# Rework of the start phase: input loads, sums of squares, modulation rows and the scale/shift of both streams are interleaved in a new order

A Trainium2 kernel in Tile, reviewed for correctness before it was run.

## The reference

~~~python
import jax, jax.numpy as jnp
from jax import lax
import numpy as np
D_MODEL = 1024
BATCH = 1
SEQ = 1024
DEPTH = 2
CTX_LEN = 256
GRID_W = 64
N_EVEN = (DEPTH + 1) // 2
N_ODD = DEPTH // 2
RET_HEADS = 4
RET_DK = 128
RET_DV = 128
RET_CHUNK = 128
ATT_HEADS = 4
ATT_KV_HEADS = 2
ATT_HD = 128
Q_BLOCK = 128
ROPE_BASE = 10000.0
CM_WIDTH = 1024
CM_GROUPS = 8
CM_GROUP_DIM = CM_WIDTH // CM_GROUPS
CM_CHUNK = 128
FF_HIDDEN = 4 * D_MODEL
EPS = 1e-6
AB_SIZES = (RET_HEADS * RET_DK, RET_HEADS * RET_DK, RET_HEADS * RET_DV, RET_HEADS * RET_DV,
            ATT_HEADS * ATT_HD, ATT_KV_HEADS * ATT_HD, ATT_KV_HEADS * ATT_HD)
AB_IN_W = sum(AB_SIZES)
AB_OUT_W = RET_HEADS * RET_DV + ATT_HEADS * ATT_HD
kernel_name = 'hybrid_retention_gqa_chunkmlp_dit'
def rms_norm(x, g):
    xf = x.astype(jnp.float32)
    y = xf * lax.rsqrt(jnp.mean(xf * xf, axis=-1, keepdims=True) + EPS)
    return (y * g.astype(jnp.float32)).astype(x.dtype)
def modulate(h, shift, scale):
    return h * (1.0 + scale) + shift
def grid_rope(L, hd):
    rows = L // GRID_W
    row = jnp.repeat(jnp.arange(rows, dtype=jnp.float32), GRID_W)
    col = jnp.tile(jnp.arange(GRID_W, dtype=jnp.float32), rows)
    n_freq = hd // 4
    inv = ROPE_BASE ** (-jnp.arange(n_freq, dtype=jnp.float32) / n_freq)
    ang = jnp.concatenate([row[:, None] * inv[None, :], col[:, None] * inv[None, :]], axis=-1)
    return jnp.cos(ang), jnp.sin(ang)
def apply_rope(x, cos, sin):
    half = x.shape[-1] // 2
    x1, x2 = x[..., :half], x[..., half:]
    cs, sn = cos[None, :, None, :], sin[None, :, None, :]
    out = jnp.concatenate([x1 * cs - x2 * sn, x1 * sn + x2 * cs], axis=-1)
    return out.astype(x.dtype)
def split_heads(t, n, d):
    return t.reshape(t.shape[0], t.shape[1], n, d)
def split_ab(p):
    out, start = [], 0
    for s in AB_SIZES:
        out.append(p[..., start:start + s])
        start += s
    return out
def retention_chunkwise(q, k, v, log_gamma, state0):
    B, L, H, dk = q.shape
    dv = v.shape[-1]
    C = RET_CHUNK
    N = L // C
    qc = q.reshape(B, N, C, H, dk)
    kc = k.reshape(B, N, C, H, dk)
    vc = v.reshape(B, N, C, H, dv)
    pos = jnp.arange(C, dtype=jnp.float32)
    rel = pos[:, None] - pos[None, :]
    decay = jnp.where((rel >= 0)[None], jnp.exp(jnp.maximum(rel, 0.0)[None] * log_gamma[:, None, None]), 0.0)
    scores = jnp.einsum('bnihd,bnjhd->bnhij', qc, kc) * decay
    intra = jnp.einsum('bnhij,bnjhe->bnihe', scores, vc)
    k_decay = jnp.exp((C - 1.0 - pos)[:, None] * log_gamma[None, :])
    q_decay = jnp.exp((pos + 1.0)[:, None] * log_gamma[None, :])
    chunk_decay = jnp.exp(C * log_gamma)[None, :, None, None]
    chunk_kv = jnp.einsum('bnjhd,jh,bnjhe->nbhde', kc, k_decay, vc)
    def step(state, kv_n):
        return chunk_decay * state + kv_n, state
    state_final, state_prev = lax.scan(step, state0, chunk_kv)
    cross = jnp.einsum('bnihd,nbhde->bnihe', qc, state_prev) * q_decay[None, None, :, :, None]
    return (intra + cross).reshape(B, L, H, dv), state_final
def retention_out(o, g):
    B, L, H, dv = o.shape
    of = o.astype(jnp.float32)
    mu = jnp.mean(of, axis=-1, keepdims=True)
    var = jnp.mean(jnp.square(of - mu), axis=-1, keepdims=True)
    y = ((of - mu) * lax.rsqrt(var + EPS)).reshape(B, L, H * dv)
    return y.astype(g.dtype) * jax.nn.silu(g)
def block_attention(q, k, v):
    B, Lq, H, hd = q.shape
    KV = k.shape[2]
    G = H // KV
    nb = Lq // Q_BLOCK
    scale = hd ** -0.5
    qb = q.reshape(B, nb, Q_BLOCK, KV, G, hd).transpose(1, 0, 2, 3, 4, 5)
    def one_block(qi):
        s = jnp.einsum('bqkgd,bskd->bkgqs', qi, k).astype(jnp.float32) * scale
        p = jax.nn.softmax(s, axis=-1)
        return jnp.einsum('bkgqs,bskd->bqkgd', p.astype(v.dtype), v)
    o = lax.map(one_block, qb)
    return o.transpose(1, 0, 2, 3, 4, 5).reshape(B, Lq, H * hd)
def mix_ab(h_lat, h_ctx, w_in, w_out, ret_decay, q_g, k_g):
    B, L, _ = h_lat.shape
    cos_r, sin_r = grid_rope(L, RET_DK)
    cos_a, sin_a = grid_rope(L, ATT_HD)
    lat = split_ab(h_lat @ w_in)
    ctx = split_ab(h_ctx @ w_in)
    flip = lambda t: jnp.flip(t, axis=1)
    rq_l = apply_rope(split_heads(lat[0], RET_HEADS, RET_DK), cos_r, sin_r)
    rk_l = apply_rope(split_heads(lat[1], RET_HEADS, RET_DK), cos_r, sin_r) * (RET_DK ** -0.5)
    rv_l = split_heads(lat[2], RET_HEADS, RET_DV)
    rq_c = split_heads(ctx[0], RET_HEADS, RET_DK)
    rk_c = split_heads(ctx[1], RET_HEADS, RET_DK) * (RET_DK ** -0.5)
    rv_c = split_heads(ctx[2], RET_HEADS, RET_DV)
    log_gamma = jax.nn.log_sigmoid(ret_decay.astype(jnp.float32))
    zero = jnp.zeros((B, RET_HEADS, RET_DK, RET_DV), jnp.float32)
    oc_f, st_f = retention_chunkwise(rq_c, rk_c, rv_c, log_gamma[0], zero)
    ol_f, _ = retention_chunkwise(rq_l, rk_l, rv_l, log_gamma[0], st_f)
    oc_b, st_b = retention_chunkwise(flip(rq_c), flip(rk_c), flip(rv_c), log_gamma[1], zero)
    ol_b, _ = retention_chunkwise(flip(rq_l), flip(rk_l), flip(rv_l), log_gamma[1], st_b)
    ret_l = retention_out(ol_f + flip(ol_b), lat[3])
    ret_c = retention_out(oc_f + flip(oc_b), ctx[3])
    aq_l = apply_rope(rms_norm(split_heads(lat[4], ATT_HEADS, ATT_HD), q_g), cos_a, sin_a)
    ak_l = apply_rope(rms_norm(split_heads(lat[5], ATT_KV_HEADS, ATT_HD), k_g), cos_a, sin_a)
    av_l = split_heads(lat[6], ATT_KV_HEADS, ATT_HD)
    aq_c = rms_norm(split_heads(ctx[4], ATT_HEADS, ATT_HD), q_g)
    ak_c = rms_norm(split_heads(ctx[5], ATT_KV_HEADS, ATT_HD), k_g)
    av_c = split_heads(ctx[6], ATT_KV_HEADS, ATT_HD)
    att_l = block_attention(aq_l, jnp.concatenate([ak_c, ak_l], axis=1), jnp.concatenate([av_c, av_l], axis=1))
    att_c = block_attention(aq_c, ak_c, av_c)
    out_l = jnp.concatenate([ret_l, att_l], axis=-1) @ w_out
    out_c = jnp.concatenate([ret_c, att_c], axis=-1) @ w_out
    return out_l, out_c
def mix_chunk_mlp(h, w_in, v_g, w_s, b_s, w_out):
    B, L, _ = h.shape
    z = jax.nn.gelu(h @ w_in)
    u, v = z[..., :CM_WIDTH], z[..., CM_WIDTH:]
    v = rms_norm(v, v_g)
    vc = v.reshape(B, L // CM_CHUNK, CM_CHUNK, CM_GROUPS, CM_GROUP_DIM)
    sv = jnp.einsum('gpq,bnqgd->bnpgd', w_s, vc) + b_s.T[None, None, :, :, None]
    return (u * sv.reshape(B, L, CM_WIDTH)) @ w_out
def sq_relu_mlp(h, w1, w2):
    return jnp.square(jax.nn.relu(h @ w1)) @ w2
def setup_inputs(seed: int = 0) -> dict:
    key = jax.random.key(seed)
    ks = jax.random.split(key, 24)
    f32 = jnp.float32
    def nrm(k, shape, scale):
        return jax.random.normal(k, shape, f32) * scale
    def gain(k, shape):
        return 1.0 + 0.01 * jax.random.normal(k, shape, f32)
    base = 1.0 - 2.0 ** (-5.0 - jnp.arange(RET_HEADS, dtype=f32))
    logit = jnp.log(base) - jnp.log1p(-base)
    ret_decay = logit[None, None, :] + 0.05 * jax.random.normal(ks[10], (N_EVEN, 2, RET_HEADS), f32)
    return {
        'x': nrm(ks[0], (BATCH, SEQ, D_MODEL), 1.0),
        'c': nrm(ks[1], (BATCH, D_MODEL), 1.0),
        'ctx': nrm(ks[2], (BATCH, CTX_LEN, D_MODEL), 1.0),
        'c_ctx': nrm(ks[3], (D_MODEL,), 1.0),
        'mod_w': nrm(ks[4], (DEPTH, D_MODEL, 6 * D_MODEL), D_MODEL ** -0.5),
        'mod_b': nrm(ks[5], (DEPTH, 6 * D_MODEL), 0.01),
        'norm1_g': gain(ks[6], (DEPTH, D_MODEL)),
        'norm2_g': gain(ks[7], (DEPTH, D_MODEL)),
        'ab_w_in': nrm(ks[8], (N_EVEN, D_MODEL, AB_IN_W), D_MODEL ** -0.5),
        'ab_w_out': nrm(ks[9], (N_EVEN, AB_OUT_W, D_MODEL), AB_OUT_W ** -0.5),
        'ret_decay': ret_decay,
        'att_q_norm_g': gain(ks[11], (N_EVEN, ATT_HD)),
        'att_k_norm_g': gain(ks[12], (N_EVEN, ATT_HD)),
        'cm_w_in': nrm(ks[13], (N_ODD, D_MODEL, 2 * CM_WIDTH), D_MODEL ** -0.5),
        'cm_v_norm_g': gain(ks[14], (N_ODD, CM_WIDTH)),
        'cm_w_s': nrm(ks[15], (N_ODD, CM_GROUPS, CM_CHUNK, CM_CHUNK), CM_CHUNK ** -0.5),
        'cm_b_s': gain(ks[16], (N_ODD, CM_GROUPS, CM_CHUNK)),
        'cm_w_out': nrm(ks[17], (N_ODD, CM_WIDTH, D_MODEL), CM_WIDTH ** -0.5),
        'ff_w1': nrm(ks[18], (DEPTH, D_MODEL, FF_HIDDEN), D_MODEL ** -0.5),
        'ff_w2': nrm(ks[19], (DEPTH, FF_HIDDEN, D_MODEL), FF_HIDDEN ** -0.5),
    }
def reference(x, c, ctx, c_ctx, mod_w, mod_b, norm1_g, norm2_g, ab_w_in, ab_w_out, ret_decay,
              att_q_norm_g, att_k_norm_g, cm_w_in, cm_v_norm_g, cm_w_s, cm_b_s, cm_w_out, ff_w1, ff_w2):
    silu_c = jax.nn.silu(c)
    silu_cc = jax.nn.silu(c_ctx)
    h_stream = ctx
    for l in range(DEPTH):
        last = l == DEPTH - 1
        is_even = l % 2 == 0
        i = l // 2
        mod_lat = (silu_c @ mod_w[l] + mod_b[l])[:, None, :]
        mod_ctx = silu_cc @ mod_w[l] + mod_b[l]
        sh1, sc1, g1, sh2, sc2, g2 = jnp.split(mod_lat, 6, axis=-1)
        csh1, csc1, cg1, csh2, csc2, cg2 = jnp.split(mod_ctx, 6, axis=-1)
        h_lat = modulate(rms_norm(x, norm1_g[l]), sh1, sc1)
        if is_even or not last:
            h_ctx = modulate(rms_norm(h_stream, norm1_g[l]), csh1, csc1)
        if is_even:
            o_lat, o_ctx = mix_ab(h_lat, h_ctx, ab_w_in[i], ab_w_out[i], ret_decay[i],
                                  att_q_norm_g[i], att_k_norm_g[i])
        else:
            o_lat = mix_chunk_mlp(h_lat, cm_w_in[i], cm_v_norm_g[i], cm_w_s[i], cm_b_s[i], cm_w_out[i])
            if not last:
                o_ctx = mix_chunk_mlp(h_ctx, cm_w_in[i], cm_v_norm_g[i], cm_w_s[i], cm_b_s[i], cm_w_out[i])
        x = x + g1 * o_lat
        x = x + g2 * sq_relu_mlp(modulate(rms_norm(x, norm2_g[l]), sh2, sc2), ff_w1[l], ff_w2[l])
        if not last:
            h_stream = h_stream + cg1 * o_ctx
            h_stream = h_stream + cg2 * sq_relu_mlp(modulate(rms_norm(h_stream, norm2_g[l]), csh2, csc2),
                                                     ff_w1[l], ff_w2[l])
    return x
_drawn_inputs = setup_inputs
def setup_inputs(seed=0):
    import zlib
    import numpy as np
    out = dict(_drawn_inputs(seed))
    spreads = {}
    factors = {'norm1_g': 6.837,
     'norm2_g': 5.456,
     'att_q_norm_g': 8.0,
     'att_k_norm_g': 8.0,
     'cm_v_norm_g': 8.0,
     'cm_b_s': 8.0}
    for name, (base, spread) in spreads.items():
        noise = np.random.default_rng([zlib.crc32(name.encode()), seed]).standard_normal(out[name].shape)
        drawn = base * np.exp(spread * noise) if base else spread * noise
        out[name] = __import__('jax').numpy.asarray(drawn.astype(out[name].dtype))
    for name, factor in factors.items():
        out[name] = (out[name] * factor).astype(out[name].dtype)
    return out
~~~

## The kernel before

This version passed the check below.

Parts that the change does not touch are left out, as marked.

~~~python
import math
from contextlib import ExitStack
import numpy as np
import concourse.bass as bass
import concourse.tile as tile
from concourse import mybir
from concourse.masks import make_identity
F32 = mybir.dt.float32
F32R = mybir.dt.float32r
AF = mybir.ActivationFunctionType
ALU = mybir.AluOpType
AX = mybir.AxisListType
P = 128
D = 1024
KT = D // P
T = 1024
NTT = T // P
TC = 256
H = 512
NH = 4
EPS = 1e-6
SCALE = 128.0 ** -0.5
NHID = 32
NW = 12
NPRO = 8
NMW = 6
WCOL = 2 * H
def hybrid_retention_gqa_chunkmlp_kernel(tc, I, out):
    nc = tc.nc
    PSUM = bass.MemoryType.PSUM
    def open_pool(name, bufs=1, **kw):
        st = ExitStack()
        pool = st.enter_context(tc.tile_pool(name=name, bufs=bufs, **kw))
# ... lines 34 to 36 left out
    sring = [stage.tile([P, WCOL], F32, name=f"st{i}") for i in range(3)]
    snext = [0]
    wpool, close_w = open_pool("wpool")
    wring = [wpool.tile([P, WCOL], F32R, name=f"wr{i}") for i in range(NW)]
# ... lines 41 to 44 left out
    def mm_tile(shape, name):
        if banks:
            return banks[0].tile(shape, F32, tag="b", bufs=8, name=name)
        return psum.tile(shape, F32, tag="mm", bufs=2, name=name)
    def aux_tile(shape, name):
        if banks:
            return banks[0].tile(shape, F32, tag="b", bufs=8, name=name)
        return psum.tile(shape, F32, tag="aux", bufs=4, name=name)
# ... lines 53 to 58 left out
    def mm3(ps, a_hi, a_lo, b_hi, b_lo, first, last, more=False):
        nc.tensor.matmul(ps, lhsT=a_hi, rhs=b_hi, start=first, stop=False, skip_group_check=more)
        nc.tensor.matmul(ps, lhsT=a_hi, rhs=b_lo, start=False, stop=False, skip_group_check=more)
        nc.tensor.matmul(ps, lhsT=a_lo, rhs=b_hi, start=False, stop=last, skip_group_check=more)
    def split(src, hi, lo, eng=nc.vector):
        nc.scalar.copy(hi, src)
        eng.tensor_tensor(lo, src, hi.bitcast(F32), ALU.subtract)
    def load_w(src, name, eng=nc.vector):
        st = st_tile()
        nc.sync.dma_start(st, src)
        hi, lo = w_tile(), w_tile()
        split(st, hi, lo, eng)
        return hi, lo
    ident = const.tile([P, P], F32, name="ident")
    make_identity(nc, ident)
    ones = const.tile([P, 1], F32, name="ones")
    nc.vector.memset(ones, 1.0)
    mhalf = const.tile([P, 8], F32, name="mhalf")
    nc.vector.memset(mhalf, -0.5)
    cc = const.tile([P, KT, 2], F32, name="cc")
    nc.sync.dma_start(cc, I["cc"])
    modb = const.tile([P, 2, 48], F32, name="modb")
    nc.sync.dma_start(modb, I["modb"])
    gains = const.tile([P, 5, KT], F32, name="gains")
    nc.sync.dma_start(gains, I["gains"])
    scc = const.tile([P, KT, 2], F32, name="scc")
    nc.scalar.activation(scc, cc, AF.Silu)
    start, close_start = open_pool("start", side="right")
    startx, close_startx = open_pool("startx", side="right")
    ctx_t = start.tile([P, KT, TC], F32, name="ctx_t")
    x_t = [startx.tile([P, T], F32, tag="x0", bufs=8, name=f"x0_{k}") for k in range(KT)]
    nc.sync.dma_start(ctx_t, I["ctxT"].rearrange("(k p) t -> p k t", p=P))
    sh1 = const.tile([P, 2, KT], F32, name="sh1")
    gs1 = const.tile([P, 2, KT], F32, name="gs1")
    def mod_cols(part, dst):
        rsb = start.tile([2, D], F32, tag="rsb", bufs=1, name=f"rsb{part}")
        nc.scalar.copy(rsb, rows[part])
        mcol = aux_tile([P, 8, 2], f"mcol{part}")
        for j in range(8):
            nc.tensor.transpose(mcol[:, j, :], rsb[:, j * P:(j + 1) * P], ident[:2, :2])
        for s in range(2):
            nc.vector.tensor_tensor(dst[:, s, :], mcol[:, :, s], modb[:, 0, part * 8:part * 8 + 8], ALU.add)
            if part == 1:
                nc.vector.scalar_tensor_tensor(dst[:, s, :], dst[:, s, :], 1.0, gains[:, 0, :], ALU.add, ALU.mult)
    mods = {}
    mpool = []
    def mod_steps(todo):
        for l, part in todo:
            acc = mpool[0].tile([P, D], F32, tag="macc", bufs=1, name=f"macc{l}{part}")
            for k in range(KT):
                st = st_tile()
                nc.sync.dma_start(st, I["mod_w"][l, k * P:(k + 1) * P, part * D:(part + 1) * D])
                if k == 0:
                    nc.vector.tensor_scalar(acc, st, scc[:, k, 0:1], None, ALU.mult)
                else:
                    nc.vector.scalar_tensor_tensor(acc, st, scc[:, k, 0:1], acc, ALU.mult, ALU.add)
                yield 1
            col = const.tile([P, KT], F32, name=f"mcol{l}{part}")
            for hf in range(2):
                tp = aux_tile([P, 4, P], f"mtp{l}{part}{hf}")
                for j in range(4):
                    nc.tensor.transpose(tp[:, j, :], acc[:, (hf * 4 + j) * P:(hf * 4 + j + 1) * P], ident)
                nc.vector.tensor_reduce(col[:, hf * 4:hf * 4 + 4], tp, axis=AX.X, op=ALU.add)
            nc.vector.tensor_tensor(col, col, modb[:, l, part * 8:part * 8 + 8], ALU.add)
            if part in (1, 4):
                gi = l * 2 + (part == 4)
                nc.vector.scalar_tensor_tensor(col, col, 1.0, gains[:, gi, :], ALU.add, ALU.mult)
            mods[(l, part)] = col
            yield 1
    modgen = mod_steps([(0, 2), (0, 3), (0, 4), (0, 5)] + [(1, p) for p in range(6)])
    def mod_run(n):
        for _ in range(n):
            if next(modgen, 0) == 0:
                return
    beside = []
    def tick(n=1):
        for _ in range(n):
            for g in list(beside):
                if next(g, 0) == 0:
                    beside.remove(g)
    def drain(*gens):
# ... lines 140 to 144 left out
    def later(g):
        beside.append(g)
        return g
    def norm_acc(pool, ss, src, first, eng=nc.gpsimd):
        if first:
            nc.scalar.activation(ss, src, AF.Square)
            return
        sq = pool.tile([P, H], F32, tag="t", bufs=4, name="sq")
        sq = sq[:, :src.shape[-1]]
        nc.scalar.activation(sq, src, AF.Square)
        eng.tensor_tensor(ss, ss, sq, ALU.add)
    def norm_rstd(pool, ss, w):
        n = w // P
        pc = aux_tile([P, 8], "nsum")
        for t in range(n):
            nc.tensor.matmul(pc[:, t:t + 1], lhsT=ss[:, t * P:(t + 1) * P], rhs=ones, start=True, stop=True)
        ms = pool.tile([P, 8], F32, tag="ms", bufs=2, name="ms")
        nc.vector.tensor_scalar(ms[:, :n], pc[:, :n], 1.0 / D, EPS, ALU.mult, ALU.add)
        rs = pool.tile([P, 8], F32, tag="rs", bufs=2, name="rs")
        nc.gpsimd.tensor_tensor(rs[:, :n], ms[:, :n], mhalf[:, :n], ALU.pow)
        return rs
    def norm_bc(rs, w):
        pb = aux_tile([P, w], "nbc")
        for t in range(w // P):
            nc.tensor.matmul(pb[:, t * P:(t + 1) * P], lhsT=rs[:, t:t + 1].broadcast_to([P, P]), rhs=ident,
                             start=True, stop=True)
        return pb
    hp_pool, close_hp = open_pool("hp")
    hc = [hp_pool.tile([P, 2, 2, TC], F32R, name=f"hc{j}") for j in range(4)]
    hl = [[hp_pool.tile([P, 2, H], F32R, name=f"h0_{hf}_{k}") for k in range(KT)] for hf in range(2)]
    parts = [([ctx_t[:, k, :] for k in range(KT)], TC, 1,
              [(hc[k // 2][:, k % 2, 0, :], hc[k // 2][:, k % 2, 1, :]) for k in range(KT)])]
    for hf in range(2):
        parts.append(([x_t[k][:, hf * H:(hf + 1) * H] for k in range(KT)], H, 0,
                      [(hl[hf][k][:, 0, :], hl[hf][k][:, 1, :]) for k in range(KT)]))
    def p_weight(gi, j):
        return load_w(I["wg"][gi, 2 * j:2 * j + 2].rearrange("k p n -> p k n"), f"g{gi}_{j}",
                      nc.vector if gi else nc.gpsimd)
    def start_sum(srcs, w, i):
        ss = start.tile([P, T], F32, tag="ssx", bufs=1, name=f"ssx{i}")[:, :w]
        for k in range(KT):
            sq = start.tile([P, T], F32, tag="sqx", bufs=2, name="sqx")[:, :w]
            nc.scalar.activation(sq, srcs[k], AF.Square)
            if k == 1:
                nc.vector.tensor_tensor(ss, sq0, sq, ALU.add)
            elif k > 1:
                nc.vector.tensor_tensor(ss, ss, sq, ALU.add)
            sq0 = sq
        return ss
    rows = [mm_tile([2, D], f"modrow{part}") for part in range(2)]
    mws = [start.tile([P, WCOL], F32, name=f"mw{i}") for i in range(NMW)]
    seq = [(part, k) for part in (1, 0) for k in range(KT)]
    def mod_load(i):
        part, k = seq[i]
        nc.sync.dma_start(mws[i % NMW], I["mod_w"][0, k * P:(k + 1) * P, part * D:(part + 1) * D])
    def mod_mm(i):
        part, k = seq[i]
        for j in range(2):
            nc.tensor.matmul(rows[part][:, j * H:(j + 1) * H], lhsT=scc[:, k, :],
                             rhs=mws[i % NMW][:, j * H:(j + 1) * H], start=(k == 0), stop=(k == KT - 1))
    W0 = []
    for i in range(2 * KT):
        if i >= NMW:
            mod_mm(i - NMW)
        if i < KT:
            nc.sync.dma_start(x_t[i], I["xT"][i * P:(i + 1) * P, :])
        mod_load(i)
        if i == 4:
            pbs = [norm_bc(norm_rstd(start, start_sum(parts[0][0], TC, 0), TC), TC)]
        if i in (8, 10, 12, 14):
            W0.append(p_weight(0, len(W0)))
        if i == 8:
            ss_x = start_sum(x_t, T, 1)
        if i == KT + NMW - 1:
            mod_cols(1, gs1)
            rs_x = norm_rstd(start, ss_x, T)
            for hf in range(2):
                pbs.append(norm_bc(rs_x[:, 4 * hf:4 * hf + 4], H))
    for i in range(2 * KT - NMW, 2 * KT):
        mod_mm(i)
    for (srcs, w, s, _), pb in zip(parts, pbs):
        for k in range(KT):
            nc.vector.scalar_tensor_tensor(srcs[k], srcs[k], gs1[:, s, k:k + 1], pb, ALU.mult, ALU.mult)
    mod_cols(0, sh1)
    for i, (srcs, w, s, outs) in enumerate(parts):
        cw = w if i == 2 else TC
        for a in range(0, w, cw):
            for k in range(KT):
                src = srcs[k][:, a:a + cw]
                hi, lo = (o[:, a:a + cw] for o in outs[k])
                shk = sh1[:, s, k:k + 1]
                nc.scalar.activation(hi, src, AF.Identity, bias=shk)
                nc.vector.scalar_tensor_tensor(lo, src, shk, hi.bitcast(F32), ALU.add, ALU.subtract)
    close_startx()
    close_start()
    rz, close_rz = open_pool("rz", side="right")
    rp, close_rp = open_pool("rp", side="right")
    tabs, close_tabs = open_pool("tabs")
    mpool.append(tabs)
    cs2 = tabs.tile([P, NTT, P], F32, name="cs2")
    sn2 = tabs.tile([P, NTT, P], F32, name="sn2")
    nc.sync.dma_start(cs2, I["cs2"])
    nc.sync.dma_start(sn2, I["sn2"])
    qkrow = tabs.tile([P, 384], F32, name="qkrow")
    nc.sync.dma_start(qkrow, I["qkg"].partition_broadcast(P))
    rel = rp.tile([P, 4, P], F32, tag="yT", bufs=1, name="rel")
    nc.sync.dma_start(rel, I["rel"])
    posr = rp.tile([P, 2, P], F32, tag="qfb", bufs=1, name="posr")
    nc.sync.dma_start(posr, I["posr"])
    posc = tabs.tile([P, 2], F32, name="posc")
    nc.sync.dma_start(posc, I["posc"])
    rd = tabs.tile([P, 8], F32, name="rd")
    nc.sync.dma_start(rd, I["rdec"].partition_broadcast(P))
    lg = tabs.tile([P, 8], F32, name="lg")
    ab = tabs.tile([P, 8], F32, name="ab")
    ex = tabs.tile([P, 8], F32, name="ex")
    uu = tabs.tile([P, 8], F32, name="uu")
    u2 = tabs.tile([P, 8], F32, name="u2")
    po = tabs.tile([P, 8], F32, name="po")
    nc.scalar.activation(ab, rd, AF.Abs)
    nc.scalar.activation(ex, ab, AF.Exp, scale=-1.0)
    nc.vector.tensor_scalar(uu, ex, 2.0, None, ALU.add)
    nc.vector.reciprocal(uu, uu)
    nc.vector.tensor_tensor(uu, uu, ex, ALU.mult)
    nc.vector.tensor_tensor(u2, uu, uu, ALU.mult)
    nc.vector.tensor_scalar(po, u2, 2.0 / 17.0, 2.0 / 15.0, ALU.mult, ALU.add)
# ... lines 271 to 274 left out
    nc.vector.tensor_scalar(lg, rd, 0.0, None, ALU.min)
    nc.vector.tensor_tensor(lg, lg, po, ALU.subtract)
    cdec = tabs.tile([P, 8], F32, name="cdec")
    nc.scalar.activation(cdec, lg, AF.Exp, scale=128.0)
    kdec = tabs.tile([P, 8], F32, name="kdec")
    dmat = [tabs.tile([P, P], F32, name=f"dmat{h}") for h in range(NH)]
    qdec = [tabs.tile([P, 2, P], F32, name=f"qdec{h}") for h in range(NH)]
    for h in range(NH):
        for d in range(2):
# ... lines 284 to 286 left out
            e = rp.tile([P, P], F32, tag=("sd", "y")[d], bufs=1, name=f"rele{d}{h}")
            nc.scalar.activation(e, rel[:, d, :], AF.Exp, scale=lg[:, j:j + 1])
            nc.vector.tensor_tensor(e, e, rel[:, 2 + d, :], ALU.mult)
            if d == 0:
                nc.vector.tensor_scalar(dmat[h], e, SCALE, None, ALU.mult)
            else:
                nc.vector.scalar_tensor_tensor(dmat[h], e, SCALE, dmat[h], ALU.mult, ALU.add)
    nc.vector.tensor_scalar(kdec, kdec, SCALE, None, ALU.mult)
    aq_d = dram.tile([4, P, T], F32, name="aq_d")
    ak_d = dram.tile([2, P, TC + T], F32, name="ak_d")
    av_d = dram.tile([2, P, 10, P], F32, name="av_d")
    yr_d = dram.tile([4, P, T], F32, name="yr_d")
    xp_d = dram.tile([KT, P, T], F32, name="xp_d")
    def p_group(gi, c0, ctx_evac, lat_evac):
        W = [p_weight(gi, j) for j in range(4)] if gi else W0
        def wap(k, hl_, a, b):
            return W[k // 2][hl_][:, (k % 2) * H + a:(k % 2) * H + b]
        def ctx_mm():
            ps = mm_tile([P, 2, H], f"pc{gi}")
            for t in range(2):
                for k in range(KT):
# ... lines 308 to 311 left out
            return ps
        at = {0: 0, 5: 4}.get(gi, 2)
        for tp in range(4):
            if tp == at:
                ctx_evac(ctx_mm())
                tick()
            ps = mm_tile([P, 2, H], f"pl{gi}_{tp}")
            for t in range(2):
                tt = tp * 2 + t
                hf, o = tt // 4, (tt % 4) * P
                for k in range(KT):
                    mm3(ps[:, t, :], hl[hf][k][:, 0, o:o + P], hl[hf][k][:, 1, o:o + P],
                        wap(k, 0, 0, H), wap(k, 1, 0, H), k == 0, k == KT - 1)
                if gi:
                    mod_run(3)
                tick()
# ... lines 328 to 334 left out
    def rope(srcv, tp, n):
        cst = cs2[:, 2 * tp:2 * tp + 2, :]
        snt = sn2[:, 2 * tp:2 * tp + 2, :]
        ta = rz.tile([P, 2, 3, P], F32, tag="ropea", bufs=1, name="ropea")[:, :, :n, :]
        tb = rz.tile([P, 2, 3, P], F32, tag="ropeb", bufs=1, name="ropeb")[:, :, :n, :]
# ... lines 340 to 346 left out
    def ztile(shape, name):
        return rz.tile(shape, F32, tag="z", bufs=7, name=name)
    def rms_heads(z, a, n, row):
        sq = rz.tile([P, 2, 3, P], F32, tag="ropea", bufs=1, name="hsq")[:, :, :n, :]
        zv = head_view(z, a, n)
        nc.scalar.activation(sq, zv, AF.Square)
        ms = rp.tile([P, 8], F32, tag="hms", bufs=2, name="hms")
        nc.vector.tensor_reduce(ms[:, :2 * n].rearrange("p (t h) -> p t h", t=2), sq, axis=AX.X, op=ALU.add)
        nc.vector.tensor_scalar(ms[:, :2 * n], ms[:, :2 * n], 1.0 / P, EPS, ALU.mult, ALU.add)
        rs = rp.tile([P, 8], F32, tag="hrs", bufs=2, name="hrs")
        nc.gpsimd.tensor_tensor(rs[:, :2 * n], ms[:, :2 * n], mhalf[:, :2 * n], ALU.pow)
        rsb_ = rs[:, :2 * n].rearrange("p (t h) -> p t h", t=2).unsqueeze(3).broadcast_to([P, 2, n, P])
        nc.vector.tensor_tensor(zv, zv, rsb_, ALU.mult)
        zf = z[:, :, a:a + n * P]
        nc.vector.tensor_tensor(zf, zf, row.unsqueeze(1).broadcast_to([P, 2, n * P]), ALU.mult)
    def a_group(G):
        def ctx_evac(ps):
# ... lines 364 to 368 left out
        def ctx_out(z):
            yield 1
            tp_ = aux_tile([P, 2, P], f"tac{G}")
            for t in range(2):
                nc.tensor.transpose(tp_[:, t, :], z[:, t, 0:P], ident)
            o = rp.tile([P, 2, P], F32, tag="qkT", bufs=1, name=f"oac{G}")
            nc.scalar.copy(o, tp_)
            nc.sync.dma_start(ak_d[G, :, 0:TC], o.rearrange("p t d -> p (t d)"))
            yield 1
        def lat_evac(tp, ps):
            z = ztile([P, 2, H], f"zal{G}_{tp}")
# ... lines 380 to 386 left out
        def lat_out(tp, z):
            yield 1
            o = rp.tile([P, 3, 2, P], F32, tag="qkT", bufs=1, name=f"oal{G}_{tp}")
            for t in range(2):
# ... lines 391 to 396 left out
            nc.sync.dma_start(ak_d[G, :, TC + tp * TC:TC + (tp + 1) * TC], o[:, 2].rearrange("p t d -> p (t d)"))
            yield 1
        p_group(4 + G, TC, ctx_evac, lat_evac)
    def r_group(h):
        Z = [None] * 4
        S = [rp.tile([P, NTT, P], F32, tag=f"S{d}", bufs=1, name=f"S{d}_{h}") for d in range(2)]
# ... lines 403 to 408 left out
        def ctx_state(z):
            vcs = rp.tile([P, 2, 2, P], F32, tag="vk", bufs=1, name=f"vc_{h}")
            for d in range(2):
                nc.scalar.activation(vcs[:, d], z[:, :, P:2 * P], AF.Copy, scale=kd[d])
            yield 1
            for d in range(2):
                vc = vcs[:, d]
                kv = aux_tile([P, 2, P], f"kvc{d}_{h}")
                for t in range(2):
                    nc.tensor.matmul(kv[:, t, :], lhsT=z[:, t, 0:P], rhs=vc[:, t, :], start=True, stop=True)
                dst = S[d][:, 0 if d == 0 else NTT - 1, :]
                nc.scalar.copy(dst, kv[:, d, :])
                nc.vector.scalar_tensor_tensor(dst, dst, cd[d], kv[:, 1 - d, :], ALU.mult, ALU.add)
            yield 1
        def lat_evac(tp, ps):
            z = ztile([P, 2, H], f"zrl{h}_{tp}")
# ... lines 425 to 432 left out
        def heads():
            for d in range(2):
                vk = rp.tile([P, NTT, P], F32, tag="vk", bufs=1, name=f"vk{d}_{h}")
                for tp in range(4):
                    nc.scalar.activation(vk[:, 2 * tp:2 * tp + 2, :], Z[tp][:, :, TC:TC + P], AF.Copy, scale=kd[d])
                yield 1
                order = list(range(NTT - 1)) if d == 0 else list(range(NTT - 1, 0, -1))
                for b in range(2):
                    part = order[b * 4:b * 4 + 4]
                    kv = aux_tile([P, 4, P], f"kv{d}_{h}_{b}")
                    for j, n in enumerate(part):
                        nc.tensor.matmul(kv[:, j, :], lhsT=zc(n, P), rhs=vk[:, n, :], start=True, stop=True)
                    for j, n in enumerate(part):
                        m = n + 1 if d == 0 else n - 1
                        nc.vector.scalar_tensor_tensor(S[d][:, m, :], S[d][:, n, :], cd[d], kv[:, j, :],
                                                       ALU.mult, ALU.add)
            for hf in range(2):
                ns = [hf * 4 + j for j in range(4)]
                pq = aux_tile([P, 4, P], f"pq{h}_{hf}")
                for j, n in enumerate(ns):
                    nc.tensor.transpose(pq[:, j, :], zc(n, 0), ident)
                qk = rp.tile([P, 2, 4, P], F32, tag="qkT", bufs=1, name=f"qk{h}_{hf}")
                nc.scalar.copy(qk[:, 0], pq)
                qfb = rp.tile([P, 2, 4, P], F32, tag="qfb", bufs=1, name=f"qfb{h}_{hf}")
                for d in range(2):
                    nc.vector.tensor_tensor(qfb[:, d], pq, qdec[h][:, d, :].unsqueeze(1).broadcast_to([P, 4, P]), ALU.mult)
                pk = aux_tile([P, 4, P], f"pk{h}_{hf}")
                for j, n in enumerate(ns):
                    nc.tensor.transpose(pk[:, j, :], zc(n, P), ident)
                nc.scalar.copy(qk[:, 1], pk)
                yield 1
                sT = aux_tile([P, 4, P], f"sT{h}_{hf}")
                for j in range(4):
                    nc.tensor.matmul(sT[:, j, :], lhsT=qk[:, 1, j, :], rhs=qk[:, 0, j, :], start=True, stop=True)
                sd = rp.tile([P, 4, P], F32, tag="sd", bufs=1, name=f"sd{h}_{hf}")
                nc.vector.tensor_tensor(sd, sT, dmat[h].unsqueeze(1).broadcast_to([P, 4, P]), ALU.mult)
                yield 1
                po_ = aux_tile([P, 4, P], f"po{h}_{hf}")
                for j, n in enumerate(ns):
                    nc.tensor.matmul(po_[:, j, :], lhsT=sd[:, j, :], rhs=zc(n, TC), start=True, stop=False)
                    nc.tensor.matmul(po_[:, j, :], lhsT=qfb[:, 0, j, :], rhs=S[0][:, n, :], start=False, stop=False)
                    nc.tensor.matmul(po_[:, j, :], lhsT=qfb[:, 1, j, :], rhs=S[1][:, n, :], start=False, stop=True)
                mv = rp.tile([P, 4, 2], F32, tag="mv", bufs=2, name="mv")
                for j in range(4):
                    bs = rp.tile([P, 6], F32, tag="bs", bufs=2, name="bs")
                    nc.vector.bn_stats(bs, po_[:, j, :])
                    nc.vector.bn_aggr(mv[:, j, :], bs)
                rs = rp.tile([P, 4], F32, tag="grs", bufs=2, name="grs")
                nc.vector.tensor_scalar(rs, mv[:, :, 1], EPS, None, ALU.add)
                nc.gpsimd.tensor_tensor(rs, rs, mhalf[:, :4], ALU.pow)
                y = rp.tile([P, 4, P], F32, tag="y", bufs=1, name=f"y{h}_{hf}")
                for j, n in enumerate(ns):
                    nc.vector.scalar_tensor_tensor(y[:, j, :], po_[:, j, :], mv[:, j, 0:1], zc(n, TC + P),
                                                   ALU.subtract, ALU.mult)
                nc.vector.tensor_tensor(y, y, rs.unsqueeze(2).broadcast_to([P, 4, P]), ALU.mult)
                yield 1
                py = aux_tile([P, 4, P], f"py{h}_{hf}")
                for j in range(4):
                    nc.tensor.transpose(py[:, j, :], y[:, j, :], ident)
                yT = rp.tile([P, H], F32, tag="yT", bufs=1, name=f"yT{h}_{hf}")
                nc.scalar.copy(yT, py.rearrange("p a b -> p (a b)"))
                nc.sync.dma_start(yr_d[h, :, hf * H:(hf + 1) * H], yT)
                yield 1
        later(heads())
    for h in range(NH):
# ... lines 498 to 504 left out
    sring.append(nt.tile([P, WCOL], F32, name="st3"))
    yf_pool, close_yf = open_pool("yf")
    yf = [yf_pool.tile([P, T], F32, name=f"yf{k}") for k in range(KT)]
# ... lines 508 to 512 left out
    def att_load(G, hh):
        if hh == 0:
            akl = load_w(ak_d[G, :, TC:], f"ak{G}")
            akc = w_tile()[:, :2 * TC].rearrange("p (a b) -> p a b", a=2)
            av = ap_.tile([P, 2, 10 * P], F32R, tag="av", bufs=2, name=f"av{G}")
            avd = av_d[G].rearrange("p n d -> p (n d)")
            for dst, src in ((akc, ak_d[G, :, 0:TC]), (av[:, :, 0:1024], avd[:, 0:1024]), (av[:, :, 1024:], avd[:, 1024:])):
                st = st_tile()[:, :src.shape[-1]]
                nc.sync.dma_start(st, src)
                split(st, dst[:, 0], dst[:, 1])
            kv_t[G] = (akl, akc, av)
        aq_t[2 * G + hh] = load_w(aq_d[2 * G + hh], f"aq{2 * G + hh}")
    def scores(head, qt):
# ... lines 526 to 533 left out
        mx = ap_.tile([P, 4], F32, tag="mx", bufs=3, name="mx")
# ... lines 535 to 537 left out
        pr = ap_.tile([P, 10, P], F32, tag="pr", bufs=3, name="pr")
        sm = ap_.tile([P, 4], F32, tag="sm", bufs=3, name="sm")
        prf = pr.rearrange("p a b -> p (a b)")
        nc.scalar.activation(prf[:, 0:TC], s2, AF.Exp, scale=SCALE, bias=mx[:, 2:3], accum_out=sm[:, 1:2])
        nc.scalar.activation(prf[:, TC:], s1, AF.Exp, scale=SCALE, bias=mx[:, 2:3], accum_out=sm[:, 0:1])
        nc.vector.tensor_tensor(sm[:, 2:3], sm[:, 0:1], sm[:, 1:2], ALU.add)
        nc.vector.reciprocal(sm[:, 3:4], sm[:, 2:3])
        if qt % 2 == 0:
            nc.vector.tensor_scalar(prf, prf, sm[:, 3:4], None, ALU.mult)
        else:
            nc.scalar.activation(prf, prf, AF.Copy, scale=sm[:, 3:4])
        pr_t[(head, qt)] = pr
    def turn(head, qt):
        if qt % 2 == 0:
            pt_t[(head, qt // 2)] = pt_pool.tile([P, 2, 10, TC], F32R, tag="pt", bufs=2, name=f"pt{head}_{qt}")
# ... lines 553 to 590 left out
    bank_pool, close_banks = open_pool("banks", space=PSUM, reuse_waits="tile")
    banks.append(bank_pool)
    def gemm_fm(ps, W, src, hf):
        for k in range(KT):
            mm3(ps, W[0][:, k * P:(k + 1) * P], W[1][:, k * P:(k + 1) * P],
                src[hf][k][:, 0, :], src[hf][k][:, 1, :], k == 0, k == KT - 1)
    FORMS = ("B11", "T2", "B21", "T3", "T1", "T4", "B22")
    fpool, close_f = open_pool("fpool", side="right", reuse_waits="tile")
    def f_tile(name, dtype=F32R):
        return fpool.tile([P, 2, H], dtype, tag="f", bufs=28, name=name)
    def tmp(name):
        return nt.tile([P, H], F32, tag="t", bufs=4, name=name)
# ... lines 603 to 607 left out
    def w_form(src, name, keep=False):
        w = src.shape[-1]
        t = f_tile(name) if keep else w_tile().rearrange("p (a b) -> p a b", a=2)
        split(src, t[:, 0, :w], t[:, 1, :w])
        return t
    def w_raw(*srcs):
        n = sum(src.shape[-2] for src in srcs)
        r = st_tile()[:, :2 * n * P]
        r = r.rearrange("p (j w) -> p j w", j=2)
        rn = r.rearrange("p j (n c) -> p j n c", c=P)
        o = 0
        for src in srcs:
            nc.sync.dma_start(rn[:, :, o:o + src.shape[-2]], src)
            o += src.shape[-2]
        return r
    def w_forms(src, name, skip=False, keep=False):
# ... lines 624 to 632 left out
        s2 = tmp(f"s2_{name}")[:, :w]
        nc.vector.tensor_tensor(s2, s1, R1[:, 0], ALU.subtract)
        f["S2"] = w_form(s2, f"w2_{name}")
        f["S1"] = w_form(s1, f"w3_{name}", keep)
        nc.vector.tensor_tensor(R2[:, 0], R1[:, 0], R2[:, 0], ALU.subtract)
        f["S3"] = w_form(R2[:, 0], f"w4_{name}")
        nc.vector.tensor_tensor(R1[:, 1], R1[:, 1], s2, ALU.subtract)
        f["S4"] = w_form(R1[:, 1], f"w5_{name}", keep)
        f["A22"] = w_form(R2[:, 1], f"w6_{name}")
        return f
    def norm_tmp(l, i):
        return [nt.tile([P, H], F32, tag="ss", bufs=2, name=f"ss{l}{i}{hf}") for hf in range(2)]
    def out_proj(l, yh, wo, xsrc, xt, x1_d, F):
        ss = norm_tmp(l, 0)
        for hf in range(2):
            sl = slice(hf * H, (hf + 1) * H)
            for m in range(KT):
                W = load_w(wo[m].rearrange("p k j -> p (k j)"), f"wo{l}_{hf}_{m}")
# ... lines 651 to 656 left out
                nc.sync.dma_start(x1_d[m, :, sl], xt[m][:, sl])
                norm_acc(nt, ss[hf], xt[m][:, sl], m == 0, nc.vector)
                tick()
            drain()
            later(norm_forms(l, hf, ss[hf], xt, F))
    def norm_forms(l, hf, ss, xt, F):
        sl = slice(hf * H, (hf + 1) * H)
        rs = norm_rstd(nt, ss, H)
        yield 1
        pb = norm_bc(rs, H)
        gs, sh = mods[(l, 4)], mods[(l, 3)]
        for t in range(4):
            for j in range(2):
                k = 2 * t + j
                x = xt[k][:, sl]
                nc.vector.scalar_tensor_tensor(x, x, gs[:, k:k + 1], pb, ALU.mult, ALU.mult)
                nc.scalar.activation(x, x, AF.Identity, bias=sh[:, k:k + 1])
            def form(n, src, eng=nc.vector):
                o = f_tile(f"{n}_{l}_{t}")
                F.setdefault(n, []).append(o)
                split(src, o[:, 0, :], o[:, 1, :], eng)
            if hf == 0:
                form("B11", xt[2 * t][:, sl])
                form("B21", xt[2 * t + 1][:, sl])
            else:
                b11, b21 = xt[2 * t][:, 0:H], xt[2 * t + 1][:, 0:H]
                b12, b22 = xt[2 * t][:, H:], xt[2 * t + 1][:, H:]
                t1, t2 = tmp(f"t1_{l}{t}"), tmp(f"t2_{l}{t}")
                nc.vector.tensor_tensor(t1, b12, b11, ALU.subtract)
                nc.vector.tensor_tensor(t2, b22, t1, ALU.subtract)
                form("T2", t2)
                nc.vector.tensor_tensor(b12, b22, b12, ALU.subtract)
                form("T3", b12)
                form("T1", t1)
                nc.vector.tensor_tensor(b21, b21, t2, ALU.subtract)
                form("T4", b21)
                form("B22", b22)
            yield 1
    def mlp_up(l, F, s_d, utemp, pro):
        def src(p):
            return lambda i: [I["w1"][l, p, i]]
        for p in [NPRO] + list(range(NPRO)) + list(range(NPRO + 1, 16)):
# ... lines 699 to 707 left out
            if early:
                nc.sync.dma_start(e1, pro[p])
                nc.sync.dma_start(s11, s_d[p][0])
            else:
                block(b, f["A11"], F["B11"], True)
                nc.scalar.copy(e1, b)
# ... lines 714 to 719 left out
            if early:
                nc.vector.tensor_tensor(u2, b, e1, ALU.add)
            else:
                nc.scalar.copy(u2, b)
            block(e, f["S1"], F["T1"], True)
            u3 = utemp(f"u3_{l}_{p}")
            if early:
                nc.vector.tensor_tensor(u3, e, e1, ALU.add)
            else:
                nc.scalar.copy(u3, e)
            block(b, f["S3"], F["T3"], False)
# ... lines 731 to 736 left out
            t1, t2 = utemp(f"q1_{l}_{p}"), utemp(f"q2_{l}_{p}")
            nc.vector.tensor_tensor(t1, u2, s11, ALU.subtract)
            put("T1", t1)
            nc.vector.tensor_tensor(t2, u3, t1, ALU.subtract)
            put("T2", t2)
            nc.vector.tensor_tensor(u2, u3, u2, ALU.subtract)
            put("T3", u2)
            block(b, f["A22"], F["T4"], False)
            if early:
                nc.vector.tensor_tensor(e1, b, e1, ALU.add)
                act(e1)
            else:
                nc.scalar.activation(e1, b, AF.Relu)
                nc.scalar.activation(e1, e1, AF.Square)
            put("B21", e1)
            t4 = utemp(f"q4_{l}_{p}")
            nc.vector.tensor_tensor(t4, e1, t2, ALU.subtract)
            put("T4", t4)
    def up_first(l, F, s_d, e_d):
        for p0 in range(0, NPRO, 4):
            ps = [mm_tile([P, H], f"uf{l}_{p0 + d}") for d in range(4)]
            W = []
            for d in range(4):
                R = w_raw(I["w1"][l, p0 + d, 0])
                W.append([w_form(R[:, j], f"wf{l}_{p0 + d}_{j}") for j in range(2)])
            for d in range(4):
                block(ps[d], W[d][0], F["B11"], True)
# ... lines 764 to 774 left out
    def mlp_down(l, xt, s_d, x1_d, done):
        S = {}
        loaded = set()
        def load_s(p):
            S[p] = {}
            for i, n in enumerate(FORMS):
                o = f_tile(f"s{n}_{l}_{p}")
                lo = o[:, 1, :]
                nc.sync.dma_start(lo.bitcast(F32), s_d[p][i])
                split(lo.bitcast(F32), o[:, 0, :], lo)
                S[p][n] = o
        def stt(o, ps_, g):
            nc.vector.scalar_tensor_tensor(o, ps_, g, o, ALU.mult, ALU.add)
        def job(*parts, keep=False):
            for p in range(max(p1 for _, _, p1 in parts)):
                if p >= min(p0 for _, p0, _ in parts) and p not in S:
                    load_s(p)
            for q, _, _ in parts:
                for m in (q, q + 4):
                    if m not in loaded:
                        nc.sync.dma_start(xt[m], x1_d[m])
                        loaded.add(m)
            name = f"d{l}_{parts[0][0]}_{parts[0][1]}"
            f = w_forms(lambda i: [I["w2"][l, q, i, :, :, p0:p1] for q, p0, p1 in parts], name, keep=keep)
            todo = [[] for _ in range(9)]
            o = 0
            for q, p0, p1 in parts:
                F = {n: [S[p][n] for p in range(p0, p1)] for n in FORMS}
# ... lines 803 to 811 left out
                def end(q, hf):
                    return lambda: done(q, hf)
                todo[0].append(step(b, ("A11", "B11"), True, x11, g1))
                todo[1].append(step(a, ("A12", "B21"), True, x11, g1))
                todo[2].append(step(b, ("S2", "T2"), False, x12, g1))
                todo[7 if keep else 3].append(step(e, ("S1", "T1"), True, x22, g2))
                todo[4].append(step(b, ("S3", "T3"), False, x22, g2))
                todo[8 if keep else 5].append(step(e, ("S4", "B22"), False, x12, g1))
# ... lines 820 to 834 left out
    def layer_mlp(l, F, close_xt, s_d, e_d, x1_d, done):
# ... lines 836 to 839 left out
        ring = [up.tile([P, H], F32, name=f"ur{l}_{i}") for i in range(16)]
# ... lines 841 to 844 left out
        xt = {m: xd.tile([P, T], F32, name=f"xd{l}_{m}") for m in (1, 5, 2, 6, 3, 7, 0, 4)}
        left = mlp_down(l, xt, s_d, x1_d, lambda q, hf: done(q, hf, xt))
        return close_xd, xt, left
    def scratch(l):
        s_d = [dram.tile([7, P, H], F32, name=f"s_d{l}_{p}") for p in range(16)]
        e_d = [dram.tile([P, H], F32, name=f"e_d{l}_{p}") for p in range(NPRO)]
        x1_d = dram.tile([KT, P, T], F32, name=f"x1_d{l}")
# ... lines 852 to 858 left out
    xt = [xa.tile([P, T], F32, name=f"xa{m}") for m in range(KT)]
    s_d, e_d, x1_d = scratch(0)
    F = {}
# ... lines 862 to 914 left out
    wsT = gp.tile([P, 8, P], F32, name="wsT")
    nc.sync.dma_start(wsT, I["wsT"])
    bsb = gp.tile([P, 8, P], F32, name="bsb")
    nc.sync.dma_start(bsb, I["bs"].partition_broadcast(P))
    vs = gp.tile([P, 8, NTT], F32, name="vs")
    for cg in range(2):
        W = v_weights(1) if cg else wv0
# ... lines 922 to 931 left out
    vt = gp.tile([P, NTT], F32, name="vt")
    nc.vector.tensor_reduce(vt, vs.rearrange("p g t -> p t g"), axis=AX.X, op=ALU.add)
    nc.vector.tensor_scalar(vt, vt, 1.0 / D, EPS, ALU.mult, ALU.add)
    vr = gp.tile([P, NTT], F32, name="vr")
    nc.gpsimd.tensor_tensor(vr, vt, mhalf, ALU.pow)
    yg = [[None] * 8 for _ in range(2)]
    def gate(g, hf, u):
# ... lines 939 to 945 left out
        if hf == 0 and g < 4:
            y = za.tile([P, 2, H], F32R, name=f"yg{g}_{hf}")
# ... lines 948 to 952 left out
    for g in range(8):
        W = load_w(I["wu"][g].rearrange("p k j -> p (k j)"), f"wu{g}")
        nc.vector.tensor_tensor(zg[g], zg[g], vr.unsqueeze(2).broadcast_to([P, NTT, P]), ALU.mult)
        for hf in range(2):
# ... lines 957 to 959 left out
            nc.scalar.activation(u, ps, AF.Gelu_apprx_tanh)
            waits.append((g, hf, u))
            if len(waits) > 1:
                gate(*waits.pop(0))
# ... lines 964 to 967 left out
    for m in range(KT):
        if m < 4:
            xt.append(f_tile(f"xb{m}", F32).rearrange("p a b -> p (a b)"))
        else:
            xt.append(xq.tile([P, T], F32, name=f"xb{m}"))
    s_d, e_d, x1_d = scratch(1)
    F = {}
# ... lines 975 to 993 left out
def lay_out(x, c, ctx, c_ctx, mod_w, mod_b, norm1_g, norm2_g, ab_w_in, ab_w_out, ret_decay,
# ... lines 995 to 1001 left out
    A = {}
# ... lines 1003 to 1036 left out
def kernel(**inputs):
    import concourse.bacc as _bacc
    from concourse.bass_utils import run_bass_kernel_spmd as _run
    A = lay_out(**{k: np.asarray(v) for k, v in inputs.items()})
    nc = _bacc.Bacc("TRN2", target_bir_lowering=False, num_devices=1, dynamic_dma_scratch_size=1024)
    I = {k: nc.dram_tensor(f"in_{k}", a.shape, mybir.dt.from_np(a.dtype), kind="ExternalInput").ap()
         for k, a in A.items()}
    out = nc.dram_tensor("out_0", (D, T), F32, kind="ExternalOutput").ap()
# ... lines 1045 to 1049 left out
~~~

## The change

The start of the kernel is bound by loading the modulation weights, the latent input and the first projection weights. The change puts the loads in one explicit order string and turns the sum of squares into a generator, so that each latent tile is squared as it arrives. It also splits the modulation-row copy from the transposes, and scales the first half of the latent tiles in smaller pieces. The first projection can then begin sooner, with unchanged arithmetic.

~~~diff
--- before.py
+++ after.py
@@ -89,11 +89,13 @@
     x_t = [startx.tile([P, T], F32, tag="x0", bufs=8, name=f"x0_{k}") for k in range(KT)]
     nc.sync.dma_start(ctx_t, I["ctxT"].rearrange("(k p) t -> p k t", p=P))
     sh1 = const.tile([P, 2, KT], F32, name="sh1")
     gs1 = const.tile([P, 2, KT], F32, name="gs1")
-    def mod_cols(part, dst):
+    def mod_row(part):
         rsb = start.tile([2, D], F32, tag="rsb", bufs=1, name=f"rsb{part}")
         nc.scalar.copy(rsb, rows[part])
+        return rsb
+    def mod_cols(part, rsb, dst):
         mcol = aux_tile([P, 8, 2], f"mcol{part}")
         for j in range(8):
             nc.tensor.transpose(mcol[:, j, :], rsb[:, j * P:(j + 1) * P], ident[:2, :2])
         for s in range(2):
@@ -178,20 +180,20 @@
         parts.append(([x_t[k][:, hf * H:(hf + 1) * H] for k in range(KT)], H, 0,
                       [(hl[hf][k][:, 0, :], hl[hf][k][:, 1, :]) for k in range(KT)]))
     def p_weight(gi, j):
         return load_w(I["wg"][gi, 2 * j:2 * j + 2].rearrange("k p n -> p k n"), f"g{gi}_{j}",
-                      nc.vector if gi else nc.gpsimd)
+                      nc.vector)
     def start_sum(srcs, w, i):
-        ss = start.tile([P, T], F32, tag="ssx", bufs=1, name=f"ssx{i}")[:, :w]
+        ss = start.tile([P, w], F32, tag=f"ssx{i}", bufs=1, name=f"ssx{i}")
         for k in range(KT):
             sq = start.tile([P, T], F32, tag="sqx", bufs=2, name="sqx")[:, :w]
             nc.scalar.activation(sq, srcs[k], AF.Square)
             if k == 1:
                 nc.vector.tensor_tensor(ss, sq0, sq, ALU.add)
             elif k > 1:
                 nc.vector.tensor_tensor(ss, ss, sq, ALU.add)
             sq0 = sq
-        return ss
+            yield ss
     rows = [mm_tile([2, D], f"modrow{part}") for part in range(2)]
     mws = [start.tile([P, WCOL], F32, name=f"mw{i}") for i in range(NMW)]
     seq = [(part, k) for part in (1, 0) for k in range(KT)]
     def mod_load(i):
@@ -201,41 +203,66 @@
         part, k = seq[i]
         for j in range(2):
             nc.tensor.matmul(rows[part][:, j * H:(j + 1) * H], lhsT=scc[:, k, :],
                              rhs=mws[i % NMW][:, j * H:(j + 1) * H], start=(k == 0), stop=(k == KT - 1))
+    def scaled(i, k, a, w):
+        srcs, _, s, _ = parts[i]
+        x = srcs[k][:, a:a + w]
+        nc.vector.scalar_tensor_tensor(x, x, gs1[:, s, k:k + 1], pbs[i][:, a:a + w], ALU.mult, ALU.mult)
+    def shifted(i, k, a, w):
+        srcs, _, s, outs = parts[i]
+        src = srcs[k][:, a:a + w]
+        hi, lo = (o[:, a:a + w] for o in outs[k])
+        shk = sh1[:, s, k:k + 1]
+        nc.scalar.activation(hi, src, AF.Identity, bias=shk)
+        nc.vector.scalar_tensor_tensor(lo, src, shk, hi.bitcast(F32), ALU.add, ALU.subtract)
     W0 = []
-    for i in range(2 * KT):
-        if i >= NMW:
-            mod_mm(i - NMW)
-        if i < KT:
-            nc.sync.dma_start(x_t[i], I["xT"][i * P:(i + 1) * P, :])
-        mod_load(i)
-        if i == 4:
-            pbs = [norm_bc(norm_rstd(start, start_sum(parts[0][0], TC, 0), TC), TC)]
-        if i in (8, 10, 12, 14):
+    pbs = []
+    nm = nx = 0
+    sum_x = start_sum(x_t, T, 1)
+    sum_c = start_sum(parts[0][0], TC, 0)
+    for what in "mmxmmxxmmxmmxmmxxwmmxwmmwmmw":
+        if what == "m":
+            if nm >= NMW:
+                mod_mm(nm - NMW)
+            mod_load(nm)
+            nm += 1
+            if nm == 4:
+                ss_c = [ss for ss in sum_c][-1]
+            if nm == NMW + 2:
+                rs_c = norm_rstd(start, ss_c, TC)
+            if nm == NMW + 4:
+                pbs.append(norm_bc(rs_c, TC))
+            if nm == NMW + KT:
+                row = mod_row(1)
+            if nm == NMW + KT + 2:
+                mod_cols(1, row, gs1)
+                for k in range(KT):
+                    scaled(0, k, 0, TC)
+        elif what == "x":
+            nc.sync.dma_start(x_t[nx], I["xT"][nx * P:(nx + 1) * P, :])
+            nx += 1
+            ss_x = next(sum_x)
+        else:
             W0.append(p_weight(0, len(W0)))
-        if i == 8:
-            ss_x = start_sum(x_t, T, 1)
-        if i == KT + NMW - 1:
-            mod_cols(1, gs1)
-            rs_x = norm_rstd(start, ss_x, T)
-            for hf in range(2):
-                pbs.append(norm_bc(rs_x[:, 4 * hf:4 * hf + 4], H))
-    for i in range(2 * KT - NMW, 2 * KT):
+    for i in range(2 * KT - NMW, 2 * KT - 2):
         mod_mm(i)
-    for (srcs, w, s, _), pb in zip(parts, pbs):
+    rs_x = norm_rstd(start, ss_x, T)
+    for i in range(2 * KT - 2, 2 * KT):
+        mod_mm(i)
+    row = mod_row(0)
+    for hf in range(2):
+        pbs.append(norm_bc(rs_x[:, 4 * hf:4 * hf + 4], H))
+    for k in range(4):
+        scaled(1, k, 0, TC)
+    mod_cols(0, row, sh1)
+    for k in range(KT):
+        shifted(0, k, 0, TC)
+    for i, a, w in ((1, 0, TC), (1, TC, TC), (2, 0, H)):
         for k in range(KT):
-            nc.vector.scalar_tensor_tensor(srcs[k], srcs[k], gs1[:, s, k:k + 1], pb, ALU.mult, ALU.mult)
-    mod_cols(0, sh1)
-    for i, (srcs, w, s, outs) in enumerate(parts):
-        cw = w if i == 2 else TC
-        for a in range(0, w, cw):
-            for k in range(KT):
-                src = srcs[k][:, a:a + cw]
-                hi, lo = (o[:, a:a + cw] for o in outs[k])
-                shk = sh1[:, s, k:k + 1]
-                nc.scalar.activation(hi, src, AF.Identity, bias=shk)
-                nc.vector.scalar_tensor_tensor(lo, src, shk, hi.bitcast(F32), ALU.add, ALU.subtract)
+            if a or i == 2 or k >= 4:
+                scaled(i, k, a, w)
+            shifted(i, k, a, w)
     close_startx()
     close_start()
     rz, close_rz = open_pool("rz", side="right")
     rp, close_rp = open_pool("rp", side="right")
~~~

## The check

The check is the build for the chip, then a run in the instruction-level simulator with its race detector on. The run must end, and the outputs must be finite and agree with the reference within bounds. The ways it can end:

A. it passes
B. a data race: two accesses to the same memory (SBUF, PSUM or DRAM) that nothing orders, a PSUM bank conflict among them
C. a semaphore race: a wait that different increments can meet, or an increment or clear that is not ordered with a wait and can change what the wait sees
D. deadlock or hang: instructions wait on each other for ever, whether the build finds the cycle, the simulator stops, or the run times out
E. NaN or inf turns up in an output or on the way
F. wrong values: finite, but they differ from the reference by more than the check allows
G. a read of memory that was never written or still holds another tile's data, or an access out of bounds
H. the build refuses the kernel: no space, an operand or instruction that the hardware rules do not allow, or a check of the builder such as low-precision accumulation
I. the chip stops the program with an error

## The review, before the run

**Order string.** `"mmxmmxxmmxmmxmmxxwmmxwmmwmmw"` holds 16 `m`, 8 `x` and 4 `w`. That matches 2·KT modulation loads, eight latent tiles and four weights for `W0`. In the loop `mod_mm` runs 0..9, then 10..13 and 14..15 follow, so each runs once. Load `nm` reuses slot `nm % 6` after `mod_mm(nm - 6)` has been issued. Safe.

**Modulation rows.** `row = mod_row(1)` runs at nm = 14, just after `mod_mm(7)`, the last matmul of part 1. `rsb` has one buffer. Its part-1 readers, the transposes in `mod_cols(1, row, gs1)` at nm = 16, come before `mod_row(0)`. Safe.

**PSUM.** `mm` takes two 2-bank tiles and `aux` four single banks, eight in all. The Trainium skill's PSUM page gives eight 2 KiB banks per partition. Late in the phase the live `aux` tiles are at most the latent sum, two broadcasts and one column tile. The context broadcast is fully read by `scaled(0, ...)` before they need its slot. Safe.

**Values.** Every context tile is scaled, then shifted. For part 1, the columns below TC with k < 4 are scaled early, and the condition `a or i == 2 or k >= 4` covers the rest exactly once. The `pbs` index matches `parts`. Moving the `split` subtraction from GpSimd to VectorE does not alter the formula.

**SBUF space.** `ssx` grows from 4 KiB to 1 + 4 KiB. Rough bytes per partition:
- constants: 1.7 KB
- stage: 12,288
- weights: 49,152
- `hp`: 81,920
- `start`: 50,304
- `startx`: 32,768

The total is about 228,130. The Trainium skill's SBUF page gives 224 KiB, or 229,376. If the DMA scratch takes 1,024 of that, about 200 bytes remain. This is tight but seems to fit; pools hidden in omitted lines could change it.

**The `sqx` ring: least trusted.** Both sums allocate from `start.tile([P, T], F32, tag="sqx", bufs=2, name="sqx")`. A generator keeps its k = 0 square in `sq0` and reads it only in its k = 1 step, `nc.vector.tensor_tensor(ss, sq0, sq, ALU.add)`. Formerly each sum ran to its end alone, so two slots sufficed. Now the two sums interleave:

1. The string starts `m m x`. The first `x` calls `next(sum_x)`, which writes square #1 (latent k = 0) and yields. Its only reader is the latent k = 1 add, which has not been issued.
2. The next `m m` brings nm to 4. There `ss_c = [ss for ss in sum_c][-1]` runs the whole context sum at once.
3. Context k = 0 writes square #2. Both slots are now taken.
4. Context k = 1 must write square #3 before its add can read #2 and #3.

Square #3 has no slot:
- Slot of #2: it is freed only by the context k = 1 add, which needs #3.
- Slot of #1: it is freed only by the latent k = 1 add, which needs the latent k = 1 square. The context sum uses #2 to #9, so that square is #10 of the same tag.

First writes within one tag follow code order, so #10 cannot overtake #3. Releases depend on every accessor of a tile, so #1 cannot be dropped early either. The cycle is #3 → release of #1 → add reading #10 → #10 behind #3. Reordering on other engines does not break it, and DMA timing is irrelevant. The scheduler should report a slot deadlock at build time.

Three `sqx` slots, a separate tag for each sum, or finishing the context sum before the first `x` would remove the cycle. A third 4 KiB slot would not fit the space estimated above. A separate context tag with two [P, TC] slots adds 2 KiB and would not fit either, unless the shared tiles shrink. Moving the context sum ahead costs no space.

Chances: A 5%, B 1%, C 1%, D 84%, E 1%, F 1%, G 2%, H 5%, I 0%.

Forecast: D.

## The result

The version deadlocked.

~~~text
DeadlockException: Deadlock detected!
Tile sqx_161 (needed by I-162, InstActivation from kernel.py::189) is waiting for a slot of tag 'sqx' (without tag= or offset=, a tile's tag is its name) of pool 'start' (bufs=2); all of that tag's slots are held by sqx_154, sqx_159.
Tile rsb0_312 (needed by I-313, InstTensorCopy from kernel.py::95) is waiting for a slot of tag 'rsb' of pool 'start' (bufs=1); all of that tag's slots are held by rsb1_252.
If the tiles on a line above must be live at the same time, raise bufs= for their tag or give some of them another tag.
  line 1072, in kernel: with tile.TileContext(nc) as tc:
~~~

## The repair

A later version passed the same check. Against the failing version:

~~~diff
--- before.py
+++ after.py
@@ -179,25 +179,24 @@
     for hf in range(2):
         parts.append(([x_t[k][:, hf * H:(hf + 1) * H] for k in range(KT)], H, 0,
                       [(hl[hf][k][:, 0, :], hl[hf][k][:, 1, :]) for k in range(KT)]))
     def p_weight(gi, j):
         return load_w(I["wg"][gi, 2 * j:2 * j + 2].rearrange("k p n -> p k n"), f"g{gi}_{j}",
                       nc.vector)
     def start_sum(srcs, w, i):
         ss = start.tile([P, w], F32, tag=f"ssx{i}", bufs=1, name=f"ssx{i}")
         for k in range(KT):
-            sq = start.tile([P, T], F32, tag="sqx", bufs=2, name="sqx")[:, :w]
-            nc.scalar.activation(sq, srcs[k], AF.Square)
-            if k == 1:
-                nc.vector.tensor_tensor(ss, sq0, sq, ALU.add)
-            elif k > 1:
+            if k == 0:
+                nc.scalar.activation(ss, srcs[k], AF.Square)
+            else:
+                sq = start.tile([P, T], F32, tag="sqx", bufs=2, name="sqx")[:, :w]
+                nc.scalar.activation(sq, srcs[k], AF.Square)
                 nc.vector.tensor_tensor(ss, ss, sq, ALU.add)
-            sq0 = sq
             yield ss
     rows = [mm_tile([2, D], f"modrow{part}") for part in range(2)]
     mws = [start.tile([P, WCOL], F32, name=f"mw{i}") for i in range(NMW)]
     seq = [(part, k) for part in (1, 0) for k in range(KT)]
     def mod_load(i):
         part, k = seq[i]
         nc.sync.dma_start(mws[i % NMW], I["mod_w"][0, k * P:(k + 1) * P, part * D:(part + 1) * D])
     def mod_mm(i):
         part, k = seq[i]
~~~

## Why

**The fault.** `start_sum` became a generator, so two sums can now be in progress at once. Both take their squares from one two-slot ring: `sq = start.tile([P, T], F32, tag="sqx", bufs=2, name="sqx")[:, :w]`. In its first step a sum writes a square, keeps it with `sq0 = sq` and yields. The only reader of that square is `nc.vector.tensor_tensor(ss, sq0, sq, ALU.add)`, one step later.

**Code order of the `sqx` tiles.** The order string starts `mmxmmx`.

1. The first `x` runs `ss_x = next(sum_x)`. The latent k = 0 square is tile #1, and no reader of it has been issued yet.
2. The next two `m` bring `nm` to 4, and `ss_c = [ss for ss in sum_c][-1]` runs the whole context sum. Its squares are #2 (k = 0) to #9 (k = 7).
3. The second `x` issues the latent k = 1 square, #10, and the add that reads #1 and #10.

**Who waits for whom.** #1 and #2 come first and take both slots. #3, the context k = 1 square, comes after them and needs a slot.

- #2 is released only after the context k = 1 add, which also reads #3.
- #1 is released only after the latent k = 1 add, which also reads #10. First writes of one tag follow code order, so #10 stands behind #3.

Neither slot can come free, so #3 is the waiter and #1 and #2 are the holders. This fits the message: `sqx_161` waits and the slots are `held by sqx_154, sqx_159`. If tile numbers rise in code order, those are #3, #1 and #2.

Before the change each sum ran to its end alone. The add of k = 0 and k = 1 then came straight after two squares, and two slots sufficed.

**The `rsb` line.** In code order, `mod_row(1)` takes the single `rsb` slot at `nm` = 14. `mod_cols(1, row, gs1)` reads it at `nm` = 16, and `mod_row(0)` comes after the loop. So `rsb0_312` waits for `rsb1_252`, whose readers are the transposes into `mcol1`.

`mcol1` is an `aux` tile that follows the context sum's `nsum` and `nbc` tiles in code order. `nsum` needs the finished context sum, which is stuck. By the code this line therefore follows from the first. The repair agrees: it leaves every `rsb` line alone, and the later version passed.

**The repair.** With `if k == 0: nc.scalar.activation(ss, srcs[k], AF.Square)` the first square goes straight into the accumulator and takes no `sqx` tile. In the `else` branch the square and its only reader, `nc.vector.tensor_tensor(ss, ss, sq, ALU.add)`, belong to the same step. With `sq0` gone, no `sqx` tile has to live across a `yield`.

Each slot then depends only on its own add. That add needs its own square and its own sum, and the sums already had separate tags, `tag=f"ssx{i}"`. Any interleaving of the two generators is now free of this cycle. The additions keep their order, so the sum is the same.

This is a cure, because it removes the long lifetime. All the changed lines of the repair belong to it. The order string, `mod_row`, `scaled`, `shifted` and the move of `p_weight` to `nc.vector` were left as they were.

**Not settled.** The message does not print the chain that holds `rsb1_252`. The other remedies (a third slot, a tag per sum, the context sum before the first `x`) were not run.

## On a chip

The build stopped with this fault, so no program for the chip came out of it. By the code the cycle is a real one and no quirk of the simulator: the waits it needs can never be met, and the Trainium skill's page "Debugging Trainium Hangs" lists an unsatisfiable set of waits among the usual causes of a kernel hang. Such a program was not run on a chip.

## The review in hindsight

The review chose D and named the tag that the tool named. The deciding step was to number the tiles of the `sqx` ring in code order across both generators, and to ask for each tile which add releases it. Its chain, "#3 → release of #1 → add reading #10 → #10 behind #3", is the cycle behind the first line of the message. It also closed two ways out: that #10 might overtake #3, and that #1 might be dropped early.

It called the `rsb` buffer safe, and the message has a second line about `rsb`. That is no real miss, since the repair leaves `rsb` as it was and passes. The review did not foresee that a stuck context sum would also leave `rsb1` held.

Its list of remedies was narrower than it could have been. It weighed a third slot, a second tag and an earlier context sum, partly by space. It did not mention that the k = 0 square can be written straight into `ss`, which needs no slot of the ring at all and is what the repair does.

## What to carry to other kernels

When a helper that ran to its end becomes a generator, look for every ring tile that it keeps across a `yield`, and count those of all generators in progress, plus the tiles that the running step still has to write, against `bufs`. Number the tiles of a shared tag in the new code order. If each held tile of the tag has a reader that needs the waiting tile or a later one of the same tag, no slot can come free. Starting an accumulation in its own accumulator tile removes such a held tile. When a deadlock message has several lines, check whether the later ones follow from the first before repairing them separately.
